# A change to a kernel

A Trainium2 kernel in Tile. Each change is traced through the code before it is run; then its result is given, and at the end why.

## The inputs

From the reference program:

~~~python
D_MODEL = 2048
BATCH = 1
SEQ = 256
DEPTH = 1
GRID_W = 64
MEM_LEN = 256
EPS = 1e-6
NA_HEADS = 8
NA_HEAD_DIM = 128
NA_WIDTH = NA_HEADS * NA_HEAD_DIM
NA_ROWS_MAX = 8
NA_COLS = 16
MLA_HEADS = 8
MLA_Q_RANK = 512
MLA_KV_RANK = 256
MLA_NOPE_DIM = 128
MLA_ROPE_DIM = 64
MLA_V_DIM = 128
MLA_QK_DIM = MLA_NOPE_DIM + MLA_ROPE_DIM
MLA_WIDTH = MLA_HEADS * MLA_V_DIM
ROPE_THETA = 10000.0
Q_BLOCK = 128
D_MIX = NA_WIDTH + MLA_WIDTH
IN_WIDTH = 3 * NA_WIDTH + MLA_Q_RANK + MLA_KV_RANK + MLA_ROPE_DIM
X_HEADS = 4
X_HEAD_DIM = D_MODEL // X_HEADS
D_FF = ((8 * D_MODEL + 3 * 256 - 1) // (3 * 256)) * 256
kernel_name = "hybrid_natten_mla_encoder"
_drawn_inputs = setup_inputs
def setup_inputs(seed: int = 0) -> dict:
    key = jax.random.key(seed)
    ks = jax.random.split(key, 24)
    def dense(k, shape, fan_in):
        return jax.random.normal(k, shape, jnp.float32) * (fan_in ** -0.5)
    def gain(k, shape):
        return 1.0 + 0.02 * jax.random.normal(k, shape, jnp.float32)
    L = DEPTH
    return {
        "x": jax.random.normal(ks[0], (BATCH, SEQ, D_MODEL), jnp.float32),
        "mem": jax.random.normal(ks[1], (BATCH, MEM_LEN, D_MODEL), jnp.float32),
        "ln_mix": gain(ks[2], (L, D_MODEL)),
        "w_in": dense(ks[3], (L, D_MODEL, IN_WIDTH), D_MODEL),
        "q_norm": gain(ks[4], (L, MLA_Q_RANK)),
        "kv_norm": gain(ks[5], (L, MLA_KV_RANK)),
        "w_uq": dense(ks[6], (L, MLA_Q_RANK, MLA_HEADS * MLA_QK_DIM), MLA_Q_RANK),
        "w_ukv": dense(ks[7], (L, MLA_KV_RANK, MLA_HEADS * (MLA_NOPE_DIM + MLA_V_DIM)), MLA_KV_RANK),
        "na_rpb": 0.1 * jax.random.normal(ks[8], (L, NA_HEADS, 2 * NA_ROWS_MAX - 1, 2 * NA_COLS - 1), jnp.float32),
        "na_out_norm": gain(ks[9], (L, NA_WIDTH)),
        "mla_out_norm": gain(ks[10], (L, MLA_WIDTH)),
        "w_out": dense(ks[11], (L, D_MIX, D_MODEL), D_MIX),
        "ln_mem": gain(ks[12], (L, D_MODEL)),
        "mem_norm": gain(ks[13], (L, D_MODEL)),
        "w_xq": dense(ks[14], (L, D_MODEL, D_MODEL), D_MODEL),
        "w_xk": dense(ks[15], (L, D_MODEL, D_MODEL), D_MODEL),
        "w_xv": dense(ks[16], (L, D_MODEL, D_MODEL), D_MODEL),
        "w_xo": dense(ks[17], (L, D_MODEL, D_MODEL), D_MODEL),
        "ln_ffn": gain(ks[18], (L, D_MODEL)),
        "w_gate": dense(ks[19], (L, D_MODEL, D_FF), D_MODEL),
        "w_up": dense(ks[20], (L, D_MODEL, D_FF), D_MODEL),
        "w_down": dense(ks[21], (L, D_FF, D_MODEL), D_FF),
        "final_norm": gain(ks[22], (D_MODEL,)),
    }
def setup_inputs(seed=0):
    import zlib
    import numpy as np
    out = dict(_drawn_inputs(seed))
    spreads = {}
    factors = {'q_norm': 5.442,
     'kv_norm': 3.457,
     'na_out_norm': 5.333,
     'mla_out_norm': 5.487,
     'ln_mem': 8.0,
     'mem_norm': 8.0,
     'ln_ffn': 5.115,
     'final_norm': 2.828}
    for name, (base, spread) in spreads.items():
        noise = np.random.default_rng([zlib.crc32(name.encode()), seed]).standard_normal(out[name].shape)
        drawn = base * np.exp(spread * noise) if base else spread * noise
        out[name] = __import__('jax').numpy.asarray(drawn.astype(out[name].dtype))
    for name, factor in factors.items():
        out[name] = (out[name] * factor).astype(out[name].dtype)
    return out
~~~

## The kernel

This version passes the check below. Parts that the changes do not touch are left out, as marked.

~~~python
import math
from contextlib import ExitStack
import numpy as np
import concourse.bass as bass
import concourse.tile as tile
from concourse import mybir
from concourse.masks import make_identity
from concourse._compat import with_exitstack
F32 = mybir.dt.float32
F32R = mybir.dt.float32r
BF16 = mybir.dt.bfloat16
AF = mybir.ActivationFunctionType
OP = mybir.AluOpType
AX = mybir.AxisListType
PSUM = bass.MemoryType.PSUM
P = 128
DM = 2048
KB = DM // P
T = 256
TT = T // P
EPS = 1e-6
GW, GR, NCOL = 64, 4, 16
NAH, MLH, XH = 8, 8, 4
RANK_Q, RANK_KV, ROPE = 512, 256, 64
FF = 5632
FHALF = (24, 20)
RPB = 15 * 31
MASKED, BIG = -1e30, 3e38
PE_EL = 1024
CW = 512
KVR = RANK_KV + ROPE
EARLY = KB
N_PIECE = 496
N_RAW = (N_PIECE + 1) // 2
RAWS = 3
SPLITS = 3
HELD = 4
G_MIX, G_MEM, G_XQ, G_FFN, G_Q, G_KV, G_NA, G_ML = 0, 16, 32, 48, 64, 68, 70, 78
N_GAIN = 86
# ... lines 40 to 46 stand in the diff
@with_exitstack
def tile_hybrid_encoder(ctx, tc, x, xt, mem, memt, gains, fgain, rope, rpb, weights, out):
    nc = tc.nc
    const = ctx.enter_context(tc.tile_pool(name="const", bufs=1))
    wp = ctx.enter_context(tc.tile_pool(name="wp", bufs=1))
    xsp = ctx.enter_context(tc.tile_pool(name="xsp", bufs=1))
    res = ctx.enter_context(tc.tile_pool(name="res", bufs=1))
    scr = ctx.enter_context(tc.tile_pool(name="scr", bufs=2))
# ... lines 55 to 61 stand in the diff
    nc.scalar.dma_start(gain, gains)
    rp = const.tile([P, 2, TT, ROPE], F32, name="rp")
    cos_t, sin_t = rp[:, 0], rp[:, 1]
    xf = {}
    def load_x(j, queue):
        xf[j] = scr.tile([P, 2, T], F32, name="xf", tag=("ev", "gate")[j % 2])
        queue.dma_start(xf[j], x[:, 2 * j:2 * j + 2, :])
    load_x(0, nc.scalar)
    ones = const.tile([P, P], F32, name="ones")
    nc.vector.memset(ones, 1.0)
    neghalf = const.tile([P, TT], F32, name="neghalf")
    nc.vector.memset(neghalf, -0.5)
    ident = const.tile([P, P], F32, name="ident")
    make_identity(nc, ident)
    keep = const.tile([P, GW], F32, name="keep")
    nc.gpsimd.memset(keep, BIG)
    for rr in range(P // GW):
        v = keep[rr * GW:(rr + 1) * GW]
        nc.gpsimd.affine_select(out=v[:, 0:48], in_=v[:, 0:48], pattern=[[1, 48]], base=8, channel_multiplier=-1,
                                compare_op=OP.is_ge, fill=MASKED)
        nc.gpsimd.affine_select(out=v[:, 16:64], in_=v[:, 16:64], pattern=[[-1, 48]], base=-9, channel_multiplier=1,
                                compare_op=OP.is_ge, fill=MASKED)
    ready = const.tile([P, TT], F32, name="ready")
# ... lines 85 to 96 stand in the diff
            self.raw, self.parts = {}, {}
        def load(self, upto):
            while self.loaded < min(upto, N_RAW):
                r = self.loaded
                self.loaded += 1
                self.raw[r] = wp.tile([P, 2 * PE_EL], F32, name="raw", tag="raw", bufs=RAWS)
                if r:
                    n = min(2, N_PIECE - 2 * r) * PE_EL
                    nc.sync.dma_start(self.raw[r][:, :n], weights[r, :, :n])
        def split(self):
            p = self.done
            self.done += 1
            r, j = divmod(p, 2)
            cuts = (0, PE_EL // 2, PE_EL) if p == 0 else (0, PE_EL)
            cuts = [slice(j * PE_EL + a, j * PE_EL + b) for a, b in zip(cuts, cuts[1:])]
            self.load(r + (1 if p < 2 else 1 + j if p < EARLY else RAWS))
            raw = self.raw[r]
            if p < 2:
                for c in cuts:
                    nc.sync.dma_start(raw[:, c], weights[r, :, c])
            if p >= N_PIECE - HELD:
                hi, lo = (self.held[:, p - N_PIECE + HELD, i] for i in range(2))
            else:
                hi = wp.tile([P, PE_EL], F32R, name="whi", tag="whi", bufs=SPLITS)
                lo = wp.tile([P, PE_EL], F32R, name="wlo", tag="wlo", bufs=SPLITS)
            for c in cuts:
                d = slice(c.start - j * PE_EL, c.stop - j * PE_EL)
                split(hi[:, d], lo[:, d], raw[:, c])
            self.parts[p] = hi, lo
        def piece(self):
            ahead = 0 if self.taken < 2 else 1 if self.taken < EARLY else SPLITS - 1
            while self.done <= min(self.taken + ahead, N_PIECE - 1):
                self.split()
            self.taken += 1
            return self.parts.pop(self.taken - 1)
    wt = Weights()
    class Background:
        def __init__(self):
            self.jobs = []
        def add(self, job):
            wait = next(job, None)
            if wait is not None:
                self.jobs.append([wait, job])
        def tick(self, n=1):
            for j in list(self.jobs):
                j[0] -= n
                while j[0] <= 0:
                    wait = next(j[1], None)
                    if wait is None:
                        self.jobs.remove(j)
                        break
                    j[0] = wait
    bg = Background()
# ... lines 150 to 163 stand in the diff
        return a[:, k]
    def linear_fm(a, nk):
        pm = psm.tile([P, 2, 2 * T], F32, name="pm", tag="pm")
        for k in range(nk):
            if k % 4 == 0:
                hi, lo = wt.piece()
            for f in range(2):
                s = slice(k % 4 * T + f * P, k % 4 * T + (f + 1) * P)
                mm_block(pm[:, f, :], hi[:, s], lo[:, s], block(a, k), k == 0, k == nk - 1)
            bg.tick()
# ... lines 174 to 182 stand in the diff
        per = PE_EL // cw
        for k in ks or range(nk):
            assert ready is None or ready() > k
            if k % per == 0:
                hi, lo = wt.piece()
            s = slice(k % per * cw, (k % per + 1) * cw)
            ak = block(a, k)
            for t in range(TT):
                o = (pm[t] if isinstance(pm, list) else pm[:, t])[:, 0:cw]
                products(o, ak, t, hi[:, s], lo[:, s], k == 0, k == nk - 1)
            bg.tick(2 if cw == CW else 1)
# ... lines 194 to 228 stand in the diff
    def rstd_job(acc, n, d, name, ready):
        while not ready():
            yield 1
        yield W_TR
# ... lines 233 to 244 stand in the diff
            pt = turn(src, f0 + f)
            if g0 is None:
                d = dst(f, 2)
                split(d[:, :, 0, :], d[:, :, 1, :], pt)
            else:
                for j in range(2):
                    d = dst(f + j, 1)
                    split(d[:, 0, 0, :], d[:, 0, 1, :], pt[:, j, :], gain[:, g0 + f + j:g0 + f + j + 1])
            if f + 2 < nf:
                yield wait
    def residual_job(pm, g, rc=None, parts=None, nxt=None, g0=None, name=None):
        cs_ = slice(g * CW, (g + 1) * CW)
        while rc is not None and rc not in rcs:
# ... lines 258 to 267 stand in the diff
        if parts is not None:
            yield 1
            for t in range(TT):
                sumsq(parts[:, t, g:g + 1], xr[:, t, cs_])
            if g == DM // CW - 1 and name:
                rcs[name] = rstd_parts(parts, DM, name)
    def parts_tile(name):
        return const.tile([P, TT, DM // CW], F32, name=f"pa_{name}")
    def split_v(pm, dst, rc=None):
        for t in range(TT):
            v = (pm[t] if isinstance(pm, list) else pm[:, t, :]).rearrange("p (h d) -> p h d", d=P)
            ts_ = slice(t * P, (t + 1) * P)
# ... lines 280 to 301 stand in the diff
        split(pk[:, :, 0, :], pk[:, :, 1, :], pt)
        done(pk)
    def mm_values(py, v, pk):
        for kt in range(TT):
# ... lines 306 to 312 stand in the diff
        vy_na = ap.tile([P, NAH, 2, T], F32R, name="vy_na")
        cs = ap.tile([P, 6, 2, T], F32R, name="cs")
        krs = [ap.tile([P, 2, T], F32R, name=f"kr{i}") for i in range(2)]
        for i in range(2):
            nc.gpsimd.memset(krs[i][(1 - i) * ROPE:(2 - i) * ROPE].bitcast(F32), 0.0)
        at_na = ExitStack()
        nap = at_na.enter_context(tc.tile_pool(name="nap", bufs=1))
        bias = nap.tile([P, TT, NAH, T], F32, name="bias")
        nb = NAH * RPB
        skew = dram.tile([GW, nb], F32, name="skew")
        pv = [[psa.tile([P, CW], F32, name="pv", tag="a") for _ in range(TT)] for _ in range(2)]
        px = parts_tile("x")
        def split_x(j):
            for i in range(2):
                k = 2 * j + i
                split(xs[:, k, 0, :], xs[:, k, 1, :], xf[j][:, i, :], gain[:, G_MIX + k:G_MIX + k + 1])
        split_x(0)
        n_x = KB // 2
        for j in range(n_x):
            ks = range(2 * j, 2 * j + 2)
            linear(xs, KB, pv[0], ks)
            if 0 < j < n_x - 1:
                load_x(j + 1, nc.sync)
                split_x(j + 1)
            if j in (3, 4):
                nc.sync.dma_start(xr[:, j - 3, :], xt[:, j - 3, :])
            linear(xs, KB, pv[1], ks)
            if j == 0:
                load_x(1, nc.sync)
                split_x(1)
            if j in (5, 6):
                for g in range(DM // CW):
                    sumsq(px[:, j - 5, g:g + 1], xr[:, j - 5, g * CW:(g + 1) * CW])
        rcs["x"] = rx = rstd_parts(px, DM, "x")
        nc.sync.dma_start(rp, rope)
        nc.sync.dma_start(skew, bass.AP(tensor=rpb.tensor, offset=rpb.offset, ap=[[0, GW], [1, nb]]))
        def load_bias():
            for rr in range(2):
                rows = slice(rr * GW, (rr + 1) * GW)
                for qt in range(TT):
                    yield W_BIAS if rr or qt else W_BIAS0
                    for r2 in range(GR):
                        off = (r2 - (2 * qt + rr) + 7) * 31 + 15
                        nc.sync.dma_start(
                            bias[rows, qt, :, r2 * GW:(r2 + 1) * GW],
                            bass.AP(tensor=skew.tensor, offset=skew.offset + off,
# ... lines 359 to 367 stand in the diff
        def rotate(dst, src, t, n):
# ... lines 369 to 378 stand in the diff
                sumsq(ss[:, t:t + 1], pm[:, t, 0:w], rx[:, t:t + 1])
# ... lines 380 to 389 stand in the diff
            yield W_TR
            yield from turn_job(ct, 0, nb_, lambda i, n: cs[:, b0 + i:b0 + i + n], G_Q + b0, 3)
            if name == "kv":
                kr = scr.tile([P, TT, 2, ROPE], F32, name="kr", tag="kr")
                for t in range(TT):
                    rotate(kr[:, t, 0:1], kt[:, t:t + 1, :], t, 1)
                    nc.gpsimd.tensor_copy(kr[:, t, 1], kr[:, t, 0])
                yield W_TR
                pt = turn(kr.rearrange("p t j c -> p t (j c)"), 0, 1)
# ... lines 399 to 405 stand in the diff
        def head_out(vy, h, acc, g0, pk):
            assert done[g0] == h
            done[g0] += 1
            py = psa.tile([P, T], F32, name="py", tag="a")
            mm_values(py, vy[:, h], pk)
            split(vy[:, h, 0, :], vy[:, h, 1, :], py, gain[:, g0 + h:g0 + h + 1])
            square_into(acc, py[:, None, :], h == 0)
        def na_head(h, qt, wait):
            yield wait
            pt = turn(qt, 2 * (h % 2))
            qk = nap.tile([P, 2, 2, T], F32R, name="qk", tag="qk", bufs=2)
            split(qk[:, :, 0, :], qk[:, :, 1, :], pt)
            yield W_QK
            ps = psa.tile([P, TT, T], F32, name="ps", tag="a")
# ... lines 420 to 426 stand in the diff
            head_out(vy_na, h, acc_na, G_NA, got[0])
        qrs = {}
        def rope_job(pm):
            rt = scr.tile([P, TT, CW], F32, name="rt", tag="ev")
            for t in range(TT):
                v, d = (a[:, t, :].rearrange("p (h c) -> p h c", c=ROPE) for a in (pm, rt))
                rotate(d, v, t, MLH)
            yield W_ROPE
            for f in range(0, 4, 2):
                pt = turn(rt, f)
                qr = ap.tile([P, 2, 2, T], F32R, name="qr", tag="qr", bufs=2)
                split(qr[:, :, 0, :], qr[:, :, 1, :], pt)
# ... lines 439 to 451 stand in the diff
        qns, pools = {}, []
        def mlp():
            if not pools:
                at_na.close()
                pools.append(at.enter_context(tc.tile_pool(name="mlp", bufs=1, reuse_waits="tile")))
            return pools[0]
        def q_job(pair, pm):
            u = combine(pm)
            yield W_EV
            qn = mlp().tile([P, 2, 2, T], F32R, name="qn", tag="qn", bufs=4)
            split(qn[:, :, 0, :], qn[:, :, 1, :], u)
            qns[pair] = qn
        def k_job(pair, pm):
            u = combine(pm)
# ... lines 466 to 473 stand in the diff
                for k in range(2):
                    for f in range(2):
                        s = slice(k * 512 + i * 256 + f * P, k * 512 + i * 256 + (f + 1) * P)
# ... lines 477 to 483 stand in the diff
            for t in range(TT):
                ts_ = slice(t * P, (t + 1) * P)
                mm_split(ps[:, t, :], qn[:, :, ts_], kns[:, h], True, False)
                mm_split(ps[:, t, :], qr[:, :, ts_], krs[h % 2], False, True)
            got = []
            yield from softmax_steps(ps, (P + ROPE) ** -0.5, pkp, got.append)
            yield W_PV
# ... lines 491 to 506 stand in the diff
    xsb = ctx.enter_context(tc.tile_pool(name="xsb", bufs=1, reuse_waits="tile"))
    x2s = xsb.tile([P, KB, 2, T], F32R, name="x2s", tag="xsB")
    p2 = parts_tile("x2")
    for g in range(DM // CW):
        bg.add(residual_job(linear(vy_ml, MLH, ready=lambda: done[G_ML]), g, "ml", p2, x2s, G_XQ, "x2"))
    with ExitStack() as at:
        pkp = at.enter_context(tc.tile_pool(name="pkx", bufs=XH, reuse_waits="tile"))
        ms = xsp.tile([P, KB, 2, T], F32R, name="ms", tag="xsA")
        pmm = parts_tile("m")
        qx = hp.tile([P, TT, DM], F32, name="qx", tag="hp")
        def load_mem():
            for i in range(4):
                r = hp.tile([P, 4, T], F32, name="mraw", tag="mraw", bufs=1)
                nc.sync.dma_start(r, mem[:, 4 * i:4 * i + 4, :])
                yield 8
                for j in range(0, 4, 2):
                    yield 8
                    for k in range(4 * i + j, 4 * i + j + 2):
                        split(ms[:, k, 0, :], ms[:, k, 1, :], r[:, k - 4 * i, :], gain[:, G_MEM + k:G_MEM + k + 1])
            for g in range(DM // CW):
                r = scr.tile([P, TT, CW], F32, name="mtok", tag="gate")
                nc.sync.dma_start(r, memt[:, :, g * CW:(g + 1) * CW])
                yield 12
                for t in range(TT):
                    sumsq(pmm[:, t, g:g + 1], r[:, t, :])
                yield 2
            rcs["m"] = rstd_parts(pmm, DM, "m")
        bg.add(load_mem())
        for g in range(XH):
            pm = linear(x2s, KB)
            evacuate(pm, qx[:, :, g * CW:(g + 1) * CW], rcs["x2"])
        kqv = xsb.tile([P, KB, 2, T], F32R, name="kqv", tag="xsB")
# ... lines 539 to 541 left out
        def xk_job(h, pm):
            kn, qn = kvx[h % 2], qxs[h % 2]
            kt = scr.tile([P, TT, CW], F32, name="kt", tag="ev")
            evacuate(pm, kt, rcs["m"])
# ... lines 546 to 548 left out
            yield from turn_job(kt, 0, 4, lambda i, n: kn[:, i:i + n])
            yield W_QK
            ps = psa.tile([P, TT, T], F32, name="ps", tag="a")
            for t in range(TT):
                for j in range(4):
                    mm_split(ps[:, t, :], qn[:, j, :, t * P:(t + 1) * P], kn[:, j], j == 0, j == 3)
            yield from softmax_steps(ps, 512 ** -0.5, pkp, lambda pk: pks.update({h: pk}))
        for h in range(XH):
            bg.add(xk_job(h, linear(ms, KB)))
        osa = hp.tile([P, KB // 2, 2, T], F32R, name="os", tag="hp")
        os_ = [(osa, k) for k in range(KB // 2)] + [(kqv, k) for k in range(KB // 2, KB)]
        def xv_job(h, pm):
            vn = kvx[h % 2]
            split_v(pm, vn, rcs["m"])
            yield W_PV
            for j in range(4):
                py = psa.tile([P, T], F32, name="py", tag="a")
                mm_values(py, vn[:, j], pks[h])
                o = block(os_, 4 * h + j)
                split(o[:, 0, :], o[:, 1, :], py)
                yield 2
        for h in range(XH):
            bg.add(xv_job(h, linear(ms, KB)))
        x3s = xsp.tile([P, KB, 2, T], F32R, name="x3s", tag="xsA")
        p3 = parts_tile("x3")
        for g in range(DM // CW):
            bg.add(residual_job(linear(os_, KB), g, None, p3, x3s, G_FFN, "x3"))
    fg = xsb.tile([P, DM], F32, name="fg")
    nc.sync.dma_start(fg, fgain)
    p4 = parts_tile("x4")
# ... lines 579 to 586 stand in the diff
        yield from residual_job(pm, g, None, p4)
# ... lines 588 to 594 stand in the diff
        hb = hp.tile([P, KB // 2, 2, T], F32R, name="hb", tag="hp")
        hs = [(ha, k) for k in range(KB)] + [(hb, k) for k in range(nf - KB)]
        for g in range(nf // 4):
# ... lines 598 to 604 stand in the diff
            for g in range(n_g):
                bg.add(residual_job(linear(hs, nf), g))
            continue
        wt.held = xsp.tile([P, HELD, 2, PE_EL], F32R, name="held", tag="xsA")
        for g in range(n_g - 1):
            bg.add(last_job(linear(hs, nf), g))
    kh = nf - HELD * PE_EL // CW
    pl = [psa.tile([P, CW], F32, name="pl", tag="a") for _ in range(TT)]
    linear(hs, nf, pl, range(kh))
# ... lines 614 to 621 stand in the diff
            j, i = divmod((k - kh) * CW, PE_EL)
            if t == 0 and i == 0:
                parts.append(wt.piece())
# ... lines 625 to 640 stand in the diff
    w = w.reshape(k // P, P, n // cw, cw).transpose(2, 1, 0, 3).reshape(n // cw, P, -1)
    per = w.shape[2] // PE_EL
    return w.reshape(n // cw, P, per, PE_EL).transpose(0, 2, 1, 3).reshape(-1, P, PE_EL)
def _weights(a):
    w = a["w_in"][0]
    n = NAH * P
    c0, c1 = 3 * n, 3 * n + RANK_Q
    qk = np.concatenate([w[:, :n].reshape(DM, NAH, P), w[:, n:2 * n].reshape(DM, NAH, P)], axis=2)
    per = PE_EL // KVR
    kvr = np.zeros((-(-KB // per) * per, P, KVR), np.float32)
# ... lines 651 to 659 stand in the diff
    ukv = a["w_ukv"][0].reshape(RANK_KV, MLH, 2 * P)
# ... lines 661 to 668 stand in the diff
    k0, j0 = 0, 0
    for nf in FHALF:
        seq.append(gu[j0:j0 + 4 * nf])
        seq.append(_pieces(a["w_down"][0][k0 * P:(k0 + nf) * P], CW))
        k0, j0 = k0 + nf, j0 + 4 * nf
    out = np.zeros((N_RAW, P, 2, PE_EL), np.float32)
    i = 0
    for s in seq:
        for p in s:
            out[i // 2, :, i % 2] = p
            i += 1
    assert i == N_PIECE
    return out.reshape(N_RAW, P, 2 * PE_EL)
def _layout(a):
    a = {k: np.asarray(v) for k, v in a.items()}
    d = {}
    fm = lambda v: np.ascontiguousarray(v[0].T.reshape(KB, P, T).transpose(1, 0, 2))
    tm = lambda v: np.ascontiguousarray(v[0].reshape(TT, P, DM).transpose(1, 0, 2))
    d["x"], d["mem"], d["xt"], d["memt"] = fm(a["x"]), fm(a["mem"]), tm(a["x"]), tm(a["mem"])
    col = lambda v: v.reshape(-1, P).T
    d["gains"] = np.ascontiguousarray(np.concatenate(
        [col(a[n]) for n in ("ln_mix", "mem_norm", "ln_mem", "ln_ffn", "q_norm", "kv_norm",
                             "na_out_norm", "mla_out_norm")], axis=1))
    d["fgain"] = np.ascontiguousarray(np.broadcast_to(a["final_norm"].reshape(1, DM), (P, DM)))
    inv = (1.0 / (np.float32(10000.0) ** (np.arange(0, ROPE, 2, dtype=np.float32) / np.float32(ROPE)))).astype(np.float32)
    ang = (np.arange(T, dtype=np.float32)[:, None] * inv[None, :]).astype(np.float32)
    cos, sin = np.cos(ang), np.sin(ang)
    tab = np.stack([np.concatenate([cos, cos], axis=1), np.concatenate([-sin, sin], axis=1)])
    d["rope"] = np.ascontiguousarray(tab.reshape(2, TT, P, ROPE).transpose(2, 0, 1, 3), dtype=np.float32)
# ... lines 698 to 701 left out
def kernel(**inputs):
# ... lines 703 to 707 left out
    for name in _ORDER:
        arrays[f"in_{name}"] = laid[name]
        args.append(nc.dram_tensor(f"in_{name}", laid[name].shape, F32, kind="ExternalInput").ap())
    args.append(nc.dram_tensor("out", (P, TT, DM), F32, kind="ExternalOutput").ap())
# ... lines 712 to 715 left out
    return np.ascontiguousarray(got.transpose(1, 0, 2)).reshape(1, T, DM)
~~~

## The check

Each version is built for the chip and then run in the instruction-level simulator with its race detector on. The run must end, and the outputs must be finite and agree with the reference within bounds. A version can fail by a data race, a semaphore race, a deadlock, NaN or inf, wrong values, a read of memory that it has not written, or a refusal by the build. The simulator fills memory that was never written with NaN and refuses most reads of bytes that still belong to an earlier tile. Tile gives a tile its slot at its first write; tiles of one tag take their slots in the order in which the code first writes them, while other ready work may be reordered; a deadlock over slots is found when the kernel is built.

## Change 1, to the kernel above

~~~diff
--- before.py
+++ after.py
@@ -40,7 +40,7 @@
 W_EV = 3
 W_TR = 5
 W_QK, W_EXP, W_PT, W_PV = 6, 3, 8, 6
-W_HEADS = 8
+W_HEADS = 7
 W_ROPE = 9
 W_BIAS0, W_BIAS = 8, 10
 N_WARM = 11
@@ -55,7 +55,7 @@
     dram = ctx.enter_context(tc.tile_pool(name="dram", bufs=1, space=bass.MemoryType.DRAM))
     psm = ctx.enter_context(tc.tile_pool(name="psm", bufs=2, space=PSUM))
     psa = ctx.enter_context(tc.tile_pool(name="psa", bufs=4, space=PSUM))
-    pe = tc.keep_in_program_order
+    ordered = tc.keep_in_program_order
     xs = xsp.tile([P, KB, 2, T], F32R, name="xs", tag="xsA")
     xr = res.tile([P, TT, DM], F32, name="xr")
     gain = const.tile([P, N_GAIN], F32, name="gain")
@@ -85,12 +85,12 @@
     nc.scalar.activation(ready, neghalf, AF.Copy)
     def split(dst_hi, dst_lo, src, scale=None):
         if scale is None:
-            nc.scalar.activation(dst_hi, src, AF.Copy)
-            nc.vector.tensor_sub(dst_lo, src, dst_hi.bitcast(F32))
+            ordered(nc.scalar.activation(dst_hi, src, AF.Copy))
+            ordered(nc.vector.tensor_sub(dst_lo, src, dst_hi.bitcast(F32)))
         else:
-            nc.scalar.activation(dst_hi, src, AF.Copy, scale=scale)
-            nc.vector.scalar_tensor_tensor(dst_lo, src, scale, dst_hi.bitcast(F32),
-                                           op0=OP.mult, op1=OP.subtract)
+            ordered(nc.scalar.activation(dst_hi, src, AF.Copy, scale=scale))
+            ordered(nc.vector.scalar_tensor_tensor(dst_lo, src, scale, dst_hi.bitcast(F32),
+                                           op0=OP.mult, op1=OP.subtract))
     class Weights:
         def __init__(self):
             self.taken = self.done = self.loaded = 0
@@ -150,14 +150,14 @@
     def mm_block(ps, whi, wlo, a, first, last):
         rhs = a.rearrange("p s t -> p (s t)")
         if last and not first:
-            pe(nc.tensor.matmul(ps[:, 0:T], wlo, a[:, 0, :], start=False, stop=False))
-            pe(nc.tensor.matmul(ps, whi, rhs, start=False, stop=True))
+            ordered(nc.tensor.matmul(ps[:, 0:T], wlo, a[:, 0, :], start=False, stop=False))
+            ordered(nc.tensor.matmul(ps, whi, rhs, start=False, stop=True))
         else:
-            pe(nc.tensor.matmul(ps, whi, rhs, start=first, stop=False))
-            pe(nc.tensor.matmul(ps[:, 0:T], wlo, a[:, 0, :], start=False, stop=last))
+            ordered(nc.tensor.matmul(ps, whi, rhs, start=first, stop=False))
+            ordered(nc.tensor.matmul(ps[:, 0:T], wlo, a[:, 0, :], start=False, stop=last))
     def mm_split(ps, a, b, first, last):
         for i, (u, v) in enumerate(((0, 0), (0, 1), (1, 0))):
-            pe(nc.tensor.matmul(ps, a[:, u, :], b[:, v, :], start=first and i == 0, stop=last and i == 2))
+            ordered(nc.tensor.matmul(ps, a[:, u, :], b[:, v, :], start=first and i == 0, stop=last and i == 2))
     def block(a, k):
         if isinstance(a, list):
             a, k = a[k]
@@ -174,9 +174,9 @@
         return pm
     def products(o, ak, t, hi, lo, first, last):
         ts_ = slice(t * P, (t + 1) * P)
-        pe(nc.tensor.matmul(o, ak[:, 0, ts_], hi, start=first, stop=False))
-        pe(nc.tensor.matmul(o, ak[:, 0, ts_], lo, start=False, stop=False))
-        pe(nc.tensor.matmul(o, ak[:, 1, ts_], hi, start=False, stop=last))
+        ordered(nc.tensor.matmul(o, ak[:, 0, ts_], hi, start=first, stop=False))
+        ordered(nc.tensor.matmul(o, ak[:, 0, ts_], lo, start=False, stop=False))
+        ordered(nc.tensor.matmul(o, ak[:, 1, ts_], hi, start=False, stop=last))
     def linear(a, nk, pm=None, ks=None, cw=CW, ready=None):
         if pm is None:
             pm = psm.tile([P, TT, CW], F32, name="pm", tag="pm")
@@ -194,35 +194,35 @@
         return pm
     def combine(pm):
         t = scr.tile([P, 2, T], F32, name="cmt", tag="sq")
-        nc.scalar.activation(t, pm[:, :, T:2 * T], AF.Copy)
+        ordered(nc.scalar.activation(t, pm[:, :, T:2 * T], AF.Copy))
         dst = scr.tile([P, 2, T], F32, name="cmu", tag="pr", bufs=3)
-        nc.vector.tensor_add(dst, pm[:, :, 0:T], t)
+        ordered(nc.vector.tensor_add(dst, pm[:, :, 0:T], t))
         return dst
     def sumsq(dst, src, scale=1.0):
         junk = scr.tile([P, CW], F32, name="junk", tag="sq")
-        nc.scalar.activation(junk[:, :src.shape[-1]], src, AF.Square, scale=scale, accum_out=dst)
+        ordered(nc.scalar.activation(junk[:, :src.shape[-1]], src, AF.Square, scale=scale, accum_out=dst))
     def square_into(acc, src, first):
         if first:
-            nc.scalar.activation(acc, src, AF.Square)
+            ordered(nc.scalar.activation(acc, src, AF.Square))
         else:
             q = scr.tile([P, 2, T], F32, name="sq", tag="sq")[:, :src.shape[1]]
-            nc.scalar.activation(q, src, AF.Square)
+            ordered(nc.scalar.activation(q, src, AF.Square))
             nc.gpsimd.tensor_tensor(acc, acc, q, op=OP.add)
     def rstd_of(sums, d, name):
         ms = const.tile([P, TT], F32, name=f"ms_{name}")
-        nc.vector.tensor_scalar(ms, sums, 1.0 / d, EPS, op0=OP.mult, op1=OP.add)
+        ordered(nc.vector.tensor_scalar(ms, sums, 1.0 / d, EPS, op0=OP.mult, op1=OP.add))
         rc = const.tile([P, TT], F32, name=f"rc_{name}")
         nc.gpsimd.tensor_tensor(rc, ms, neghalf, op=OP.pow)
         return rc
     def rstd_parts(parts, d, name):
         sums = const.tile([P, TT], F32, name=f"su_{name}")
-        nc.vector.tensor_reduce(sums, parts, axis=AX.X, op=OP.add)
+        ordered(nc.vector.tensor_reduce(sums, parts, axis=AX.X, op=OP.add))
         return rstd_of(sums, d, name)
     def rstd_col(acc, n, d, name):
         pc = psa.tile([P, 2 * T], F32, name="pc", tag="a")
         for t in range(TT):
             for j in range(n):
-                pe(nc.tensor.matmul(pc[:, t:t + 1], acc[:, j, t * P:(t + 1) * P], ones[:, 0:1],
+                ordered(nc.tensor.matmul(pc[:, t:t + 1], acc[:, j, t * P:(t + 1) * P], ones[:, 0:1],
                                  start=j == 0, stop=j == n - 1))
         return rstd_of(pc[:, 0:TT], d, name)
     rcs = {}
@@ -233,12 +233,12 @@
         rcs[name] = rstd_col(acc, n, d, name)
     def evacuate(pm, dst, rc, w=CW):
         for t in range(TT):
-            nc.scalar.activation(dst[:, t, :], pm[:, t, 0:w], AF.Copy, scale=rc[:, t:t + 1])
+            ordered(nc.scalar.activation(dst[:, t, :], pm[:, t, 0:w], AF.Copy, scale=rc[:, t:t + 1]))
     def turn(src, f0, nf=2):
         pt = psa.tile([P, 2, T], F32, name="pt", tag="a")
         for f in range(nf):
             for t in range(TT):
-                pe(nc.tensor.transpose(pt[:, f, t * P:(t + 1) * P], src[:, t, (f0 + f) * P:(f0 + f + 1) * P], ident))
+                ordered(nc.tensor.transpose(pt[:, f, t * P:(t + 1) * P], src[:, t, (f0 + f) * P:(f0 + f + 1) * P], ident))
         return pt[:, :nf]
     def turn_job(src, f0, nf, dst, g0=None, wait=2):
         for f in range(0, nf, 2):
@@ -258,10 +258,10 @@
             yield 1
         for t in range(TT):
             if rc is None:
-                nc.vector.tensor_add(xr[:, t, cs_], xr[:, t, cs_], pm[:, t, :])
+                ordered(nc.vector.tensor_add(xr[:, t, cs_], xr[:, t, cs_], pm[:, t, :]))
             else:
-                nc.vector.scalar_tensor_tensor(xr[:, t, cs_], pm[:, t, :], rcs[rc][:, t:t + 1], xr[:, t, cs_],
-                                               op0=OP.mult, op1=OP.add)
+                ordered(nc.vector.scalar_tensor_tensor(xr[:, t, cs_], pm[:, t, :], rcs[rc][:, t:t + 1], xr[:, t, cs_],
+                                               op0=OP.mult, op1=OP.add))
         if nxt is not None:
             yield W_TR
             yield from turn_job(xr, 4 * g, 4, lambda i, n: nxt[:, 4 * g + i:4 * g + i + n], g0 + 4 * g)
@@ -280,22 +280,22 @@
             split(dst[:, :, 0, ts_], dst[:, :, 1, ts_], v, None if rc is None else rc[:, t:t + 1])
     def softmax_steps(s, scale, pkp, done):
         nm = scr.tile([P, TT], F32, name="nm", tag="nm", bufs=4)
-        nc.vector.tensor_reduce(nm, s, axis=AX.X, op=OP.max, negate=True)
+        ordered(nc.vector.tensor_reduce(nm, s, axis=AX.X, op=OP.max, negate=True))
         b, sc = nm, 1.0
         if scale is not None:
             b = scr.tile([P, TT], F32, name="nb", tag="nb", bufs=4)
-            nc.vector.tensor_scalar_mul(b, nm, scale)
+            ordered(nc.vector.tensor_scalar_mul(b, nm, scale))
             sc = scale
         yield W_EXP
         pr = s if scale is None else scr.tile([P, TT, T], F32, name="pr", tag="pr", bufs=3)
         sums = scr.tile([P, TT], F32, name="sums", tag="sums", bufs=4)
         for t in range(TT):
-            nc.scalar.activation(pr[:, t, :], s[:, t, :], AF.Exp, bias=b[:, t:t + 1], scale=sc,
-                                 accum_out=sums[:, t:t + 1])
+            ordered(nc.scalar.activation(pr[:, t, :], s[:, t, :], AF.Exp, bias=b[:, t:t + 1], scale=sc,
+                                 accum_out=sums[:, t:t + 1]))
         rs = scr.tile([P, TT], F32, name="rs", tag="rs", bufs=4)
-        nc.vector.reciprocal(rs, sums)
+        ordered(nc.vector.reciprocal(rs, sums))
         for t in range(TT):
-            nc.scalar.activation(pr[:, t, :], pr[:, t, :], AF.Copy, scale=rs[:, t:t + 1])
+            ordered(nc.scalar.activation(pr[:, t, :], pr[:, t, :], AF.Copy, scale=rs[:, t:t + 1]))
         yield W_PT
         pt = turn(pr, 0)
         pk = pkp.tile([P, TT, 2, T], F32R, name="pk", tag="pk")
@@ -306,7 +306,7 @@
             mm_split(py, v[:, :, kt * P:(kt + 1) * P], pk[:, kt], kt == 0, kt == TT - 1)
     idle = psa.tile([P, 2 * T], F32, name="idle", tag="a")
     for _ in range(N_WARM):
-        pe(nc.tensor.matmul(idle[:, 0:P], ones, ones, start=True, stop=True))
+        ordered(nc.tensor.matmul(idle[:, 0:P], ones, ones, start=True, stop=True))
     with ExitStack() as at:
         ap = at.enter_context(tc.tile_pool(name="ap", bufs=1))
         pkp = at.enter_context(tc.tile_pool(name="pkp", bufs=2))
@@ -359,9 +359,9 @@
                                     ap=[[nb - 1, GW], [RPB, NAH], [1, GW]]))
             for qt in range(TT):
                 for h in range(0, NAH, 4):
-                    yield W_BIAS // 2
+                    yield W_BIAS // 3
                     v = bias[:, qt, h:h + 4].rearrange("p h (r c) -> p (h r) c", c=GW)
-                    nc.vector.tensor_tensor(v, v, keep[:, None, :].to_broadcast([P, 4 * GR, GW]), op=OP.min)
+                    ordered(nc.vector.tensor_tensor(v, v, keep[:, None, :].to_broadcast([P, 4 * GR, GW]), op=OP.min))
         for i in range(2):
             split_v(pv[i], vy_na[:, 4 * i:4 * i + 4], rx)
         bg.add(load_bias())
@@ -369,10 +369,10 @@
             half = ROPE // 2
             c, s = (v[:, t, None, :].to_broadcast([P, n, ROPE]) for v in (cos_t, sin_t))
             b = scr.tile([P, NAH, ROPE], F32, name="rotb", tag="sq")[:, :n]
-            nc.vector.tensor_mul(dst, src, c)
-            nc.vector.tensor_mul(b[:, :, :half], src[:, :, half:], s[:, :, :half])
-            nc.vector.tensor_mul(b[:, :, half:], src[:, :, :half], s[:, :, half:])
-            nc.vector.tensor_add(dst, dst, b)
+            ordered(nc.vector.tensor_mul(dst, src, c))
+            ordered(nc.vector.tensor_mul(b[:, :, :half], src[:, :, half:], s[:, :, :half]))
+            ordered(nc.vector.tensor_mul(b[:, :, half:], src[:, :, :half], s[:, :, half:]))
+            ordered(nc.vector.tensor_add(dst, dst, b))
         def compressed(pm, w, name, b0, nb_):
             ss = const.tile([P, TT], F32, name=f"ss_{name}")
             for t in range(TT):
@@ -380,10 +380,10 @@
             if name == "kv":
                 kt = scr.tile([P, TT, ROPE], F32, name="kt", tag="kt")
                 for t in range(TT):
-                    nc.scalar.activation(kt[:, t, :], pm[:, t, w:w + ROPE], AF.Copy, scale=rx[:, t:t + 1])
+                    ordered(nc.scalar.activation(kt[:, t, :], pm[:, t, w:w + ROPE], AF.Copy, scale=rx[:, t:t + 1]))
             yield W_EV
             both = const.tile([P, TT], F32, name=f"both_{name}")
-            nc.vector.tensor_mul(both, rx, rstd_of(ss, w, name))
+            ordered(nc.vector.tensor_mul(both, rx, rstd_of(ss, w, name)))
             yield W_EV
             ct = scr.tile([P, TT, CW], F32, name="ct", tag="ev")
             evacuate(pm, ct[:, :, 0:w], both, w)
@@ -399,7 +399,6 @@
                 for i in range(2):
                     rows = slice(i * ROPE, (i + 1) * ROPE)
                     split(krs[i][rows, 0, :], krs[i][rows, 1, :], pt[rows, 0, :])
-        bg.add(compressed(linear(xs, KB), RANK_Q, "q", 0, 4))
         bg.add(compressed(linear(xs, KB, cw=KVR), RANK_KV, "kv", 4, 2))
         acc_na = ap.tile([P, 1, T], F32, name="acc_na", tag="accy", bufs=2)
         done = {G_NA: 0, G_ML: 0}
@@ -420,7 +419,7 @@
             for t in range(TT):
                 mm_split(ps[:, t, :], qk[:, 0, :, t * P:(t + 1) * P], qk[:, 1], True, True)
             s = scr.tile([P, TT, T], F32, name="s", tag="pr", bufs=3)
-            nc.vector.scalar_tensor_tensor(s, ps, P ** -0.5, bias[:, :, h], op0=OP.mult, op1=OP.add)
+            ordered(nc.vector.scalar_tensor_tensor(s, ps, P ** -0.5, bias[:, :, h], op0=OP.mult, op1=OP.add))
             got = []
             yield from softmax_steps(s, None, pkp, got.append)
             yield W_PV
@@ -439,13 +438,12 @@
                 qrs[f], qrs[f + 1] = qr[:, 0], qr[:, 1]
                 yield 2
         for i in range(NAH // 2):
-            if i == NAH // 2 - 1:
-                bg.add(rope_job(linear(cs, 4)))
             pm = linear(xs, KB)
             qt = scr.tile([P, TT, CW], F32, name="qt", tag="ev")
             evacuate(pm, qt, rx)
             for j in range(2):
-                bg.add(na_head(2 * i + j, qt, W_TR + (14 if i < NAH // 2 - 1 else 2) * j))
+                bg.add(na_head(2 * i + j, qt, W_TR + 12 * j))
+        bg.add(compressed(linear(xs, KB), RANK_Q, "q", 0, 4))
         ml = xsp.tile([P, KB, 2, T], F32R, name="ml", tag="xsA")
         vy_ml, kns = ml[:, :MLH], ml[:, MLH:]
         acc_ml = ap.tile([P, 1, T], F32, name="acc_ml", tag="accy", bufs=2)
@@ -466,8 +464,9 @@
             yield W_EV
             kn = kns[:, 2 * pair:2 * pair + 2]
             split(kn[:, :, 0, :], kn[:, :, 1, :], u)
-        def mla_project(pair):
+        def project_q(pair):
             bg.add(q_job(pair, linear_fm(cs, 4)))
+        def project_k(pair):
             hi, lo = wt.piece()
             for i in range(2):
                 pm = psm.tile([P, 2, 2 * T], F32, name="pm", tag="pm")
@@ -477,7 +476,8 @@
                         mm_block(pm[:, f, :], hi[:, s], lo[:, s], cs[:, 4 + k], k == 0, k == 1)
                     bg.tick()
                 bg.add(k_job(pair + i, pm))
-            bg.add(q_job(pair + 1, linear_fm(cs, 4)))
+        def project_v(i):
+            split_v(linear(cs[:, 4:6], 2), vy_ml[:, 4 * i:4 * i + 4])
         def mla_head(h):
             qn, qr = qns[h // 2][:, h % 2], qrs[h // 2]
             ps = psa.tile([P, TT, T], F32, name="ps", tag="a")
@@ -491,16 +491,21 @@
             head_out(vy_ml, h, acc_ml, G_ML, got[0])
         def mla_heads():
             for h in range(MLH):
-                yield W_HEADS if h else 1
+                yield W_HEADS if h else W_ROPE
                 bg.add(mla_head(h))
-        mla_project(0)
-        for i in range(2):
-            split_v(linear(cs[:, 4:6], 2), vy_ml[:, 4 * i:4 * i + 4])
+        project_v(0)
+        project_k(0)
+        project_v(1)
+        project_q(0)
+        bg.add(rope_job(linear(cs, 4)))
+        project_q(1)
         bg.add(mla_heads())
         bg.add(rstd_job(acc_na, 1, NAH * P, "na", lambda: done[G_NA] == NAH))
         for g in range(DM // CW):
             if g == 1:
-                mla_project(2)
+                project_k(2)
+                project_q(2)
+                project_q(3)
             bg.add(residual_job(linear(vy_na, NAH, ready=lambda: done[G_NA]), g, rc="na"))
         bg.add(rstd_job(acc_ml, 1, MLH * P, "ml", lambda: done[G_ML] == MLH))
     hp = ctx.enter_context(tc.tile_pool(name="hp", bufs=1, reuse_waits="tile"))
@@ -579,8 +584,8 @@
     def hidden_job(h, k, gate, pu):
         u = scr.tile([P, TT, CW], F32, name="u", tag="ev")
         for t in range(TT):
-            nc.vector.scalar_tensor_tensor(u[:, t, :], pu[:, t, :], rcs["x3"][:, t:t + 1], gate[:, t, :],
-                                           op0=OP.mult, op1=OP.mult)
+            ordered(nc.vector.scalar_tensor_tensor(u[:, t, :], pu[:, t, :], rcs["x3"][:, t:t + 1], gate[:, t, :],
+                                           op0=OP.mult, op1=OP.mult))
         yield W_TR
         yield from turn_job(u, 0, 4, lambda i, n: h[:, k + i:k + i + n])
     def last_job(pm, g):
@@ -588,7 +593,7 @@
         for t in range(TT):
             yield 2
             c = slice(g * CW, (g + 1) * CW)
-            nc.vector.tensor_mul(xr[:, t, c], xr[:, t, c], fg[:, c])
+            ordered(nc.vector.tensor_mul(xr[:, t, c], xr[:, t, c], fg[:, c]))
     n_g = DM // CW
     for half, nf in enumerate(FHALF):
         ha = xsb.tile([P, KB, 2, T], F32R, name="ha", tag="xsB")
@@ -598,7 +603,7 @@
             pm = linear(x3s, KB)
             gate = scr.tile([P, TT, CW], F32, name="gate", tag="gate")
             for t in range(TT):
-                nc.scalar.activation(gate[:, t, :], pm[:, t, :], AF.Silu, scale=rcs["x3"][:, t:t + 1])
+                ordered(nc.scalar.activation(gate[:, t, :], pm[:, t, :], AF.Silu, scale=rcs["x3"][:, t:t + 1]))
             h, k = hs[4 * g]
             bg.add(hidden_job(h, k, gate, linear(x3s, KB)))
         if half == 0:
@@ -614,8 +619,8 @@
     c, c1 = slice((n_g - 1) * CW, n_g * CW), slice((n_g - 2) * CW, (n_g - 1) * CW)
     base, ms4, r4 = (const.tile([P, TT], F32, name=n) for n in ("base", "ms4", "r4"))
     for t in range(TT):
-        nc.vector.tensor_reduce(base[:, t:t + 1], p4[:, t, 0:n_g - 1], axis=AX.X, op=OP.add)
-    nc.vector.tensor_scalar(base, base, 1.0 / DM, EPS, op0=OP.mult, op1=OP.add)
+        ordered(nc.vector.tensor_reduce(base[:, t:t + 1], p4[:, t, 0:n_g - 1], axis=AX.X, op=OP.add))
+    ordered(nc.vector.tensor_scalar(base, base, 1.0 / DM, EPS, op0=OP.mult, op1=OP.add))
     parts = []
     for t in range(TT):
         for k in range(kh, nf):
@@ -625,16 +630,16 @@
             hi, lo = parts[j]
             products(pl[t], block(hs, k), t, hi[:, i:i + CW], lo[:, i:i + CW], False, k == nf - 1)
             bg.tick()
-        nc.vector.tensor_add(xr[:, t, c], xr[:, t, c], pl[t])
+        ordered(nc.vector.tensor_add(xr[:, t, c], xr[:, t, c], pl[t]))
         sumsq(p4[:, t, n_g - 1:n_g], xr[:, t, c])
-        nc.vector.scalar_tensor_tensor(ms4[:, t:t + 1], p4[:, t, n_g - 1:n_g], 1.0 / DM, base[:, t:t + 1],
-                                       op0=OP.mult, op1=OP.add)
+        ordered(nc.vector.scalar_tensor_tensor(ms4[:, t:t + 1], p4[:, t, n_g - 1:n_g], 1.0 / DM, base[:, t:t + 1],
+                                       op0=OP.mult, op1=OP.add))
         r = r4[:, t:t + 1]
         nc.gpsimd.tensor_tensor(r, ms4[:, t:t + 1], neghalf[:, 0:1], op=OP.pow)
-        nc.scalar.activation(xr[:, t, 0:c1.start], xr[:, t, 0:c1.start], AF.Copy, scale=r)
+        ordered(nc.scalar.activation(xr[:, t, 0:c1.start], xr[:, t, 0:c1.start], AF.Copy, scale=r))
         nc.scalar.dma_start(out[:, t, 0:c1.start], xr[:, t, 0:c1.start])
-        nc.vector.tensor_scalar_mul(xr[:, t, c1], xr[:, t, c1], r)
-        nc.vector.scalar_tensor_tensor(xr[:, t, c], xr[:, t, c], r, fg[:, c], op0=OP.mult, op1=OP.mult)
+        ordered(nc.vector.tensor_scalar_mul(xr[:, t, c1], xr[:, t, c1], r))
+        ordered(nc.vector.scalar_tensor_tensor(xr[:, t, c], xr[:, t, c], r, fg[:, c], op0=OP.mult, op1=OP.mult))
         nc.sync.dma_start(out[:, t, c1.start:], xr[:, t, c1.start:])
 def _pieces(w, cw):
     k, n = w.shape
@@ -651,9 +656,7 @@
     kvr[:KB] = w[:, c1:].reshape(KB, P, KVR)
     kvr = kvr.reshape(-1, per, P, KVR).transpose(0, 2, 1, 3).reshape(-1, P, per * KVR)
     kvr = np.pad(kvr, ((0, 0), (0, 0), (0, PE_EL - per * KVR)))
-    qkp = _pieces(qk.reshape(DM, 2 * n), CW)
-    last = len(qkp) - len(qkp) * 2 // NAH
-    seq = [_pieces(w[:, 2 * n:3 * n], CW).reshape(2, -1, P, PE_EL).transpose(1, 0, 2, 3).reshape(-1, P, PE_EL), _pieces(w[:, c0:c1], CW), kvr, qkp[:last]]
+    seq = [_pieces(w[:, 2 * n:3 * n], CW).reshape(2, -1, P, PE_EL).transpose(1, 0, 2, 3).reshape(-1, P, PE_EL), kvr, _pieces(qk.reshape(DM, 2 * n), CW), _pieces(w[:, c0:c1], CW)]
     uq = a["w_uq"][0].reshape(RANK_Q, MLH, P + ROPE)
     nope = _pieces(uq[:, :, :P].reshape(RANK_Q, -1), T)
     rot = _pieces(uq[:, :, P:].reshape(RANK_Q, -1), CW)
@@ -661,8 +664,7 @@
     uk = _pieces(ukv[:, :, :P].reshape(RANK_KV, -1), CW)
     uv = _pieces(ukv[:, :, P:].reshape(RANK_KV, -1), CW)
     o1, o2 = (_pieces(v, CW) for v in np.split(a["w_out"][0], 2))
-    project = [[nope[2 * i:2 * i + 1], uk[i:i + 1], nope[2 * i + 1:2 * i + 2]] for i in range(2)]
-    seq += [rot, qkp[last:]] + project[0] + [uv, o1[:4]] + project[1] + [o1[4:], o2]
+    seq += [uv[:1], uk[:1], uv[1:], nope[:1], rot, nope[1:2], o1[:4], uk[1:], nope[2:], o1[4:], o2]
     seq += [_pieces(a[k][0], CW) for k in ("w_xq", "w_xk", "w_xv", "w_xo")]
     g, u = (a[k][0].reshape(DM, FF // CW, CW) for k in ("w_gate", "w_up"))
     gu = _pieces(np.stack([g, u], axis=2).reshape(DM, 2 * FF), CW)
~~~

### Trace

1. Hunks in order.
- `W_HEADS` goes from 8 to 7.
- `pe` becomes `ordered`, and ScalarE and VectorE instructions in `split`, `combine`, `sumsq`, `square_into`, the rstd helpers, `evacuate`, softmax, `rotate`, the residuals and the tail are wrapped in it. Operands stay the same.
- `load_bias` waits `W_BIAS // 3` before each min on `bias`.
- `compressed(..., "q", 0, 4)` moves from before the kv compression to after the four NA projections. It writes `cs[:, 0:4]`.
- `rope_job(linear(cs, 4))` leaves the NA loop, and the NA head delay becomes `W_TR + 12 * j`.
- `mla_project` splits into `project_q` and `project_k`, and the `split_v` loop that stood after `mla_project(0)` becomes `project_v`, with a new call order. The first `mla_heads` wait becomes `W_ROPE`.
- The host weight sequence is reordered to v, kvr, qk, cq, uv[0], uk[0], uv[1], nope[0], rot, nope[1], o1[:4], uk[1], nope[2:], o1[4:], o2.

2. Does the weight order match its consumers? `linear(xs, KB)` takes 16/2 = 8 pieces at CW. kvr uses per = 1024//320 = 3, so ceil(16/3) = 6 pieces, and it comes directly after v in both code and host. The NA loop takes 4 x 8 = 32 pieces of qk, then cq takes 8. `project_v(0)` takes one piece (two k of 512), `project_k(0)` one, `project_v(1)` one and `project_q(0)` one (four k of 256). Rope takes two, matching `rot` of 512 x 512, and `project_q(1)` takes one. Then g = 0 takes o1[:4]. At g = 1, `project_k(2)` takes uk[1] and the two q calls take nope[2] and nope[3], before o1[4:]. Every piece matches, and the total is unchanged because no block is added or dropped.

3. Does the shorter bias schedule still precede `bias[:, :, h]`? The kvr linear ticks 1 x 16, and each NA linear ticks 2 x 16 = 32. The waits are 8, 10, 10, 10 for the loads. The first load comes at kvr tick 8 and leaves 2 of the next wait after tick 16. The loads then come at ticks 2, 12 and 22 of the first NA linear. The mins wait 3, which takes two calls of 2, so they come at 26, 30, then 2 and 6 of the second NA linear. Head 0 waits 5 (reached at 6) and `W_QK` = 6, so it reads `bias` at tick 12 of that linear. All four mins are emitted by then.

4. Does `at_na.close()` come before the last `nap.tile`? It runs in the first `q_job`, after `project_q(0)`. Head 7 starts with wait 5 + 12 = 17, met at tick 18 of the cq linear. It makes `qk` there and reads `bias` at 24, inside that linear's 32 ticks. The close comes later, so this concern ends.

5. Is `cs[:, 4:6]` present for `project_v(0)`? The kv job was added before the four NA linears, which supply 128 ticks. Its own waits are 3, 3, 5 and then one turn. It is written long before.

6. Is `cs[:, 0:4]` present for `project_q(0)`? The job is now `bg.add(compressed(linear(xs, KB), RANK_Q, "q", 0, 4))`. Its argument finishes first, so the 32 ticks of that linear do not count towards the job. `add` runs it through `sumsq` to the first `yield W_EV`, giving counter 3. The later waits are `W_EV` = 3, then `W_TR` = 5 after `evacuate`, then `turn_job(ct, 0, nb_, ..., G_Q + b0, 3)`. That emits the turn for f = 0, yields 3, and emits the turn for f = 2. A counter that overshoots is replaced by the new wait (`j[0] = wait`), so nothing carries over.

7. Running the ticks by hand:
- `project_v(0)`: `linear(cs[:, 4:6], 2)` calls `bg.tick(2)` twice. The counter goes 3, 1, -1. `both` is emitted and the counter becomes 3.
- `project_k(0)`: `bg.tick()` stands in the k loop, two per i, four in all. The counter goes 2, 1, 0, `ct` is filled and the counter becomes 5, then 4.
- `project_v(1)`: two `tick(2)`. The counter goes 2, 0. The f = 0 turn is emitted, `cs[:, 0:2]` is split, and the counter becomes 3.
- `project_q(0)`: `linear_fm(cs, 4)` performs `mm_block(..., block(a, k), ...)` before its `bg.tick()`.
  - k = 0 reads `cs[:, 0]`, which is written; counter 2.
  - k = 1 reads `cs[:, 1]`, which is written; counter 1.
  - k = 2 reads `cs[:, 2]`. Its only writer is the f = 2 turn, which has not been emitted. After this read the counter reaches 0, and only then are `cs[:, 2]` and `cs[:, 3]` written.
  - k = 3 reads written bytes.

8. Can anything else advance the job or order the write first? `split_v`, `bg.add` and the `ml` and `acc_ml` tiles do not tick, and other jobs hold their own counters. `linear_fm` has no `ready` assert. Dependencies follow the order in which the code emits accesses, so the later split is a write after the read and cannot supply it. The matmuls at k = 2 for f = 0 and f = 1 read both halves of `cs[:, 2]`. `cs` is a single `ap` tile made once, its slot taken by the kv splits, and no earlier code writes index 2. The order is fixed by counters on every schedule.

9. Do the other movements add anything? `rope_job(linear(cs, 4))` follows `project_q(0)` and finds all four blocks written. For NA completion, head 7 goes 18, 24, 28 in the cq linear, then `W_PT` and `W_PV` end within the `project_*` calls before o1 at g = 0. The ordering wrappers add program order to instructions emitted in that same order, and operand legality is unchanged.

10. The forecast rests on step 7. A matmul reads a block of `cs` three ticks too early, before its first write, with certainty and with no alternative schedule. The bytes would hold the simulator's NaN fill, so a NaN report is the neighbouring possibility, but the cause met first is a read of never-written memory.

Verdict before the run: it reads memory that it has not written, or goes out of bounds (chance of passing: 4 in 100).

### Result

The version read memory that it had not written, or went out of bounds.

~~~text
RuntimeError: Attempt to read data for sbuf tensor cs_129 (id: 17) accessed memory that's uninitialized
~~~

## Trying a fix

Step 7 found this fault: the uninitialized read of `cs` is the k = 2 matmul in `project_q(0)`, one tick before the f = 2 turn. Lowering the `turn_job` wait from 3 to 2 supplies that tick and keeps the new weight order; the kv job's `turn_job` has only one turn.

~~~diff
--- before.py
+++ after.py
@@ -389,5 +389,5 @@
             evacuate(pm, ct[:, :, 0:w], both, w)
             yield W_TR
-            yield from turn_job(ct, 0, nb_, lambda i, n: cs[:, b0 + i:b0 + i + n], G_Q + b0, 3)
+            yield from turn_job(ct, 0, nb_, lambda i, n: cs[:, b0 + i:b0 + i + n], G_Q + b0, 2)
             if name == "kv":
                 kr = scr.tile([P, TT, 2, ROPE], F32, name="kr", tag="kr")
~~~

The f = 0 turn still comes at the last tick of `project_v(1)` and leaves counter 2. The ticks after k = 0 and k = 1 bring it to 0, so `cs[:, 2:4]` is split before k = 2 reads it. No tile is added, and the PSUM tile of the turn is consumed at once. The build already passed with nearly this order. The remaining risk is a later fault that the first one hid. Chance of passing: 88 in 100.

The patched version passed the check.

The run confirms that one tick less of wait closes the reported read, and no second fault showed; the patched version was not run on a chip. The patch cures the fault: the f = 2 split is now emitted before the k = 2 matmul. It gives up one tick between the two turns and leaves no spare tick. Adding the q job one NA projection earlier, its weights moved too, is another place, untested.

## Why change 1 failed

The deciding rule is in the code: counters fix emission order, and a write emitted after a read cannot feed it. The original kernel compressed q before the kv and NA linears, which gave ample ticks.

A chip would be harmed too (not run): the matmul would use whatever bytes SBUF held, so the q projection would be wrong.

The trace in hindsight. The forecast was right, by the right cause. Step 7 decided it, with step 8 showing that no later write can supply the read. Step 10 is false in "three ticks too early": 3 is the counter when `project_q(0)` begins, while at the read of `cs[:, 2]` it is 1, so the read comes one tick early. The patched version bears this out: one tick less of wait was enough. The result settles step 10's doubt between a NaN report and an uninitialized read: the simulator refused the read. No deciding step rested on left-out lines.

To carry over. When a tick-driven job that fills a buffer is moved nearer to that buffer's readers, count its yields against the ticks of each call between them, block by block, noting whether each read stands before or after its tick.
